# A change to a kernel

A Trainium2 kernel in raw Bass. Each change is traced through the code before it is run; then its result is given, and at the end why.

## The inputs

From the reference program:

~~~python
D_MODEL = 1024
BATCH = 1
SEQ = 256
DEPTH = 2
GRID_W = 64
CTX_LEN = 256
NA_HEADS = 8
NA_HEAD_DIM = 64
NA_WIDTH = NA_HEADS * NA_HEAD_DIM
NA_KR_MAX = 8
NA_KC = 16
SC_WIDTH = D_MODEL - NA_WIDTH
SC_CONV_W = 3
IN_WIDTH = 3 * NA_WIDTH + 3 * SC_WIDTH
CONF_CONV_W = 31
N_EXPERTS = 16
N_GROUPS = 4
EXPERTS_PER_GROUP = N_EXPERTS // N_GROUPS
TOP_K = 2
EXPERT_FF = 512
N_EVEN = (DEPTH + 1) // 2
N_ODD = DEPTH // 2
EPS = 1e-6
kernel_name = "hybrid_natten_shortconv_conformer_grouped_moe_dit"
SPLITS = [NA_WIDTH, 2 * NA_WIDTH, 3 * NA_WIDTH, 3 * NA_WIDTH + SC_WIDTH, 3 * NA_WIDTH + 2 * SC_WIDTH]
_drawn_inputs = setup_inputs
def setup_inputs(seed: int = 0) -> dict:
    key = jax.random.key(seed)
    ks = iter(jax.random.split(key, 32))
    nrm = lambda shape, s: jax.random.normal(next(ks), shape, jnp.float32) * s
    d = D_MODEL
    return {
        "x": nrm((BATCH, SEQ, d), 1.0),
        "c": nrm((BATCH, d), 1.0),
        "ctx": nrm((BATCH, CTX_LEN, d), 1.0),
        "c_ctx": nrm((d,), 1.0),
        "norm1_g": 1.0 + nrm((DEPTH, d), 0.02),
        "norm2_g": 1.0 + nrm((DEPTH, d), 0.02),
        "w_mod": nrm((DEPTH, d, 6 * d), 0.5 * d ** -0.5),
        "b_mod": nrm((DEPTH, 6 * d), 0.02),
        "na_w_in": nrm((N_EVEN, d, IN_WIDTH), d ** -0.5),
        "na_rpb": nrm((N_EVEN, NA_HEADS, 2 * NA_KR_MAX - 1, 2 * NA_KC - 1), 0.02),
        "sc_conv_w": nrm((N_EVEN, SC_CONV_W, SC_WIDTH), SC_CONV_W ** -0.5),
        "ab_w_out": nrm((N_EVEN, d, d), d ** -0.5),
        "cf_pw1_w": nrm((N_ODD, d, 2 * d), d ** -0.5),
        "cf_pw1_b": nrm((N_ODD, 2 * d), 0.02),
        "cf_dw_w": nrm((N_ODD, CONF_CONV_W, d), CONF_CONV_W ** -0.5),
        "cf_dw_b": nrm((N_ODD, d), 0.02),
        "cf_ln_g": 1.0 + nrm((N_ODD, d), 0.02),
        "cf_ln_b": nrm((N_ODD, d), 0.02),
        "cf_pw2_w": nrm((N_ODD, d, d), d ** -0.5),
        "cf_pw2_b": nrm((N_ODD, d), 0.02),
        "router_w": nrm((d, N_EXPERTS), d ** -0.5),
        "router_b": nrm((N_EXPERTS,), 0.01),
        "moe_w1": nrm((DEPTH, N_EXPERTS, d, EXPERT_FF), d ** -0.5),
        "moe_w3": nrm((DEPTH, N_EXPERTS, d, EXPERT_FF), d ** -0.5),
        "moe_w2": nrm((DEPTH, N_EXPERTS, EXPERT_FF, d), EXPERT_FF ** -0.5),
        "final_g": 1.0 + nrm((d,), 0.02),
    }
def setup_inputs(seed=0):
    import zlib
    import numpy as np
    out = dict(_drawn_inputs(seed))
    spreads = {}
    factors = {'na_rpb': 64.0,
     'cf_pw1_b': 5.407,
     'cf_ln_g': 16.992,
     'cf_ln_b': 7.218,
     'cf_pw2_b': 13.894,
     'final_g': 8.093}
    for name, (base, spread) in spreads.items():
        noise = np.random.default_rng([zlib.crc32(name.encode()), seed]).standard_normal(out[name].shape)
        drawn = base * np.exp(spread * noise) if base else spread * noise
        out[name] = __import__('jax').numpy.asarray(drawn.astype(out[name].dtype))
    for name, factor in factors.items():
        out[name] = (out[name] * factor).astype(out[name].dtype)
    return out
~~~

## The kernel

This version passes the check below. Parts that the changes do not touch are left out, as marked.

~~~python
from contextlib import ExitStack
from dataclasses import dataclass
import concourse.bass as bass
from concourse import mybir
F32 = mybir.dt.float32
F32R = mybir.dt.float32r
I32 = mybir.dt.int32
ALU = mybir.AluOpType
ACT = mybir.ActivationFunctionType
AX = mybir.AxisListType
P = 128
D = 1024
# ... lines 13 to 15 left out
NT = SEQ // P
# ... lines 17 to 26 left out
EXPERTS = 16
GROUPS = 4
PER_GROUP = EXPERTS // GROUPS
# ... lines 30 to 49 left out
C_KEY = C_STACK + QUAD
C_FULL = C_KEY + EXPERTS
C_N = C_FULL + EXPERTS
# ... lines 53 to 154 left out
        self.at = {u: n for n, u in enumerate(self.order)}
# ... lines 156 to 187 left out
def ring_plan():
    slot, before, filled = {}, {}, {}
    held, fills = [None] * RING, [0] * RING
    def put(key, s, follows=None):
        slot[key], before[key] = s, held[s] if follows is None else follows
        held[s] = key
        fills[s] += 1
        filled[key] = 16 * fills[s]
    def experts(L, raws, n_split):
# ... lines 197 to 200 left out
        for d, u in enumerate(MAIN.order):
# ... lines 202 to 205 left out
            s = min(range(low, RING), key=lambda i: MAIN.at[held[i][2]])
# ... lines 207 to 210 left out
    raws = sorted(range(RAW), key=lambda i: MAIN.at[held[i][2]])
# ... lines 212 to 219 left out
        self.L, self.i, self.sems, self.base = L, i, sems, base
# ... lines 221 to 239 left out
def program(nc, x, c, ctx, c_ctx, norm1_g, norm2_g, w_mod, b_mod, na_w_in, na_rpb, sc_conv_w, ab_w_out,
            cf_pw1_w, cf_pw1_b, cf_dw_w, cf_dw_b, cf_ln_g, cf_ln_b, cf_pw2_w, cf_pw2_b, router_w, router_b,
            moe_w1, moe_w3, moe_w2, final_g, consts, bias_scratch, mod_scratch, out):
    with ExitStack() as stack:
# ... lines 244 to 259 left out
        cst = sb("cst", [P, C_N])
# ... lines 261 to 263 left out
        rw = sb("rw", [P, KC, QUAD])
        shcol = sb("shcol", [P, 2, 4])
        shlog = sb("shlog", [P, EXPERTS])
        rb = sb("rb", [P, EXPERTS])
        stat = sb("stat", [P, 3, 4])
        flag = sb("flag", [P, 2, EXPERTS + 1], I32)
        pair = sb("pair", [P, KC, QUAD])
        room = nc.sbuf_usable_end - nc.sbuf_base - 64
        arena = nc.sbuf_base + 31 & ~31
        sb("arena", [P, room // 4])
        def at(name, shape, kb, dt=F32, base=None):
            n = 4
            for s in shape[1:]:
                n *= s
            where = (arena if base is None else base) + int(kb * 1024)
            assert base is not None or int(kb * 1024) + n <= room, (name, kb, room)
            return nc.alloc_sbuf_tensor_at(name, shape, dt, offset=where)
        raw = ring
        whi = at("whi", [P, SPL, UNIT], RAW * UNIT * 4 / 1024, F32R, base=ring_at)
        wlo = at("wlo", [P, SPL, UNIT], (RAW + SPL) * UNIT * 4 / 1024, F32R, base=ring_at)
        hThi = at("hThi", [P, 2, KC, SEQ], 0, F32R)
        hTlo = at("hTlo", [P, 2, KC, SEQ], 16, F32R)
        hx = at("hx", [P, NT, D], 32)
        hc = at("hc", [P, NT, D], 40)
        ctxt = at("ctxt", [P, NT, D], 52)
        early = at("early", [R_EARLY, P], 0)
        stage = at("stage", [R_N - R_EARLY, P], 48.5)
        early_rows = at("early_rows", [P, 2, QW], 20)
        smod = at("smod", [P, 2 * KC, 2], 68.5)
        xT = (at("xT", [P, KC, SEQ], 60), at("ctxT", [P, KC, SEQ], 0, base=mods_at))
        dwsort = at("dwsort", [STEPS, SHIFTS * D], 8, base=mods_at)
        rpbt = at("rpbt", [HEADS * 7, P], 48)
        mod_acc = (at("mod_acc0", [P, D], 64.25), at("mod_acc1", [P, D], 68.65625))
        shrow = (at("shrow0", [P, P], 0), at("shrow1", [P, P], 24.25))
        kT = at("kT", [P, 4, SEQ + CTX], 32)
        vv = at("vv", [P, 4, NA], 40)
        khi = at("khi", [P, 4, SEQ + CTX], 8, F32R)
        klo = at("klo", [P, 4, SEQ + CTX], 24, F32R)
        qhi = at("qhi", [P, 4, SEQ], 48, F32R)
        qlo = at("qlo", [P, 4, SEQ], 0, F32R, base=keep_at)
        gcT = at("gcT", [P, 4, SEQ], 52)
        ghp = at("ghp", [P, 4, SEQ + 2], 56)
        cvT = at("cvT", [P, 4, SEQ], 60.25)
        catHi = at("catHi", [P, KC, SEQ], 64.5, F32R)
        catLo = at("catLo", [P, KC, SEQ], 0, F32R, base=mods_at)
        prob = at("prob", [P, 2, 512], 52)
        bias = at("bias", [P, HEADS, NT, SEQ], 2 * D * 4 / 1024, base=mods_at)
        probT = at("probT", [P, 4, 4, P], 32)
        gated = at("gated", [P, 4, SEQ], 64.5)
        smx = sb("smx", [P, 3, 2])
        ytmp = at("ytmp", [P, 2, BLOCK], 30.5)
        htok = at("htok", [P, NT, D], 0)
        pick = at("pick", [P, NT, TURNS, 2, SLOTS], 8, F32R)
# ... lines 317 to 323 stand in the diff
        silu = at("silu", [P, 2, 2 * P], 49.5)
        spread = at("spread", [P, 2, 2, SEQ], 51.5, F32R)
        hid = at("hid", [P, 2, 2 * P], 46)
        rt = at("rt", [P, 14, NT, EXPERTS], 55.5)
        pairs = at("pairs", [P, 2, NT * GROUPS, PER_GROUP ** 2], 58)
        hidT = at("hidT", [P, 2, 2 * P], 57.5)
        junk = at("junk", [P, NT, D], 16)
        hTr = at("hTr", [P, KC, SEQ], 60)
        part = at("part", [P, NT, P], 68)
        yg = at("yg", [P, 2, HALF], 60)
        yhi = at("yhi", [P, 2, HALF], 64, F32R)
        ylo = at("ylo", [P, 2, HALF], 68, F32R)
        fThi = at("fThi", [P, KC, SEQ], 0, F32R)
        fTlo = at("fTlo", [P, KC, SEQ], 8, F32R)
        uT = at("uT", [P, KC, UPAD], 16)
        pbB = at("pbB", [P, D], 25)
        sg = at("sg", [P, 2, SEQ], 29)
        mB = at("mB", [P, SEQ], 31)
        rB = at("rB", [P, SEQ], 32)
        vB = at("vB", [P, SEQ], 33)
        dg = at("dg", [P, 2, SHIFTS, STEPS, QUAD], 34)
        urep = at("urep", [P, 3, SHIFTS, REP], 42)
        sThi = at("sThi", [P, KC, SEQ], 34, F32R)
        sTlo = at("sTlo", [P, KC, SEQ], 42, F32R)
        sT = at("sT", [P, KC, SEQ], 16)
        fh = at("fh", [P, NT, D], 45)
        cs = at("cs", [P, KC, 2, SEQ], 56)
        cT = cs[:, :, 0, :]
        ytmp2 = at("ytmp2", [P, 2, BLOCK], 8)
        ps = stack.enter_context(nc.psum_tensor("ps", [P, 8, HALF], F32))
        ident = cst[:, C_ID:C_ID + P]
        consts_in = sem("consts_in")
        early_in = sem("early_in")
        rows_in = sem("rows_in")
        x_in = sem("x_in")
        ctx_in = sem("ctx_in")
        small_in = sem("small_in")
        pw2b_in = sem("pw2b_in")
        raw_in = [sem(f"raw_in{i}") for i in range(RING)]
        w_rounded = sem("w_rounded")
        unit_done = sem("unit_done")
        tensor_unit = sem("tensor_unit")
        w_used = sem("w_used")
        mod_bias_in = sem("mod_bias_in")
        rows_clear = sem("rows_clear")
        mod_row = sem("mod_row")
        mod_summed = sem("mod_summed")
        mod_out = [sem("mod_out0"), sem("mod_out1")]
        mod_in = [sem(f"mod_in{i}") for i in range(4)]
        final_in = sem("final_in")
        ones_set = sem("ones_set")
        rows_T = sem("rows_T")
        cols_set = sem("cols_set")
# ... lines 377 to 415 left out
        vec = sem("vec")
# ... lines 417 to 419 left out
        g2_in = sem("g2_in")
# ... lines 421 to 428 left out
        flag_set = sem("flag_set")
# ... lines 430 to 447 left out
        def main_pass(L):
            return Pass(L, 0, main_sems, L)
# ... lines 450 to 470 left out
        def _(eng):
            def free(key):
                prior = BEFORE[key]
# ... lines 474 to 477 left out
                elif prior[0] == "moe":
                    main_pass(prior[1]).wait(eng, "used", MAIN.at[prior[2]] + 1)
# ... lines 480 to 508 left out
            def expert_at(L, place, known):
                if place < len(FIXED):
                    return slice(FIXED[place], FIXED[place] + 1)
                if place not in known:
                    if len(known) == 0:
                        eng.wait_ge(flag_set, 2 * L + 1)
                    known[place] = eng.value_load(flag[0:1, L, place:place + 1], min_val=0, max_val=EXPERTS - 1)
                return bass.ds(known[place], 1)
            def load_experts(L):
                p, known = main_pass(L), {}
# ... lines 519 to 521 left out
                eng.wait_ge(flag_set, 2 * L + 2)
                over = eng.value_load(flag[0:1, L, EXPERTS:EXPERTS + 1], min_val=0, max_val=1)
                with eng.If(over > 0):
                    p, known = over_pass(L), {}
                    main_pass(L).wait(eng, "used", N_UNITS)
# ... lines 527 to 559 left out
        def _(eng):
# ... lines 561 to 580 left out
            def gate_fill(v):
                eng.wait_ge(mod_out[v % 2], 16 * (v // 2))
                for half in range(2):
                    eng.dma_start(g2h[half * SLOTS:(half + 1) * SLOTS, :],
                                  mod_scratch[v, half * HALF:(half + 1) * HALF].partition_broadcast(SLOTS)).then_inc(g2_in, 16)
# ... lines 586 to 590 left out
            eng.dma_start(bias_scratch, rpbt[:].unsqueeze(1).broadcast_to([HEADS * 7, GRID_W, P])).then_inc(rpb_out, 16)
# ... lines 592 to 598 left out
            eng.dma_start(cst[:, P:], consts[:, P:]).then_inc(small_in, 16)
            eng.dma_start(rw[:, :, 0:EXPERTS], router_w.rearrange("(k p) n -> p k n", p=P)).then_inc(small_in, 16)
# ... lines 601 to 650 left out
        def _(eng):
# ... lines 652 to 780 left out
            def experts(L):
# ... lines 782 to 798 left out
                A.activation(rt[:, 0], rt[:, 8], ACT.Sigmoid).then_inc(route_act, 1)
# ... lines 800 to 845 left out
                run(main_pass(L))
                eng.wait_ge(flag_set, 2 * L + 2)
                over = eng.value_load(flag[0:1, L, EXPERTS:EXPERTS + 1], min_val=0, max_val=1)
# ... lines 849 to 861 left out
            norm(4, [xres[:, 0], xres[:, 1]], [junk[:, 0], junk[:, 1]], lambda t: main_pass(0).wait(eng, "added", MAIN.n_added - 2 + 2 * t))
# ... lines 863 to 907 left out
            norm(6, [xres[:, 0], xres[:, 1]], [junk[:, 0], junk[:, 1]],
                 lambda t: main_pass(1).wait(eng, "added", MAIN.n_added - 2 + 2 * t))
        @block.vector
        def _(eng):
            V = nc.vector
            own = [0]
            def link(ins):
                own[0] += 1
                ins.then_inc(vec, 1)
                eng.wait_ge(vec, own[0])
# ... lines 918 to 922 left out
            def mod_add(u):
# ... lines 924 to 930 left out
                if k == 0:
                    V.tensor_scalar(acc[:], raw_unit(u), pair[:, k, 0:1], None, ALU.mult).then_inc(unit_done, 1)
                else:
                    eng.wait_ge(unit_done, done_count(FIRST.index(("mod", v, k - 1))))
                    V.scalar_tensor_tensor(out=acc[:], in0=raw_unit(u), scalar=pair[:, k, 0:1], in1=acc[:],
                                           op0=ALU.mult, op1=ALU.add).then_inc(unit_done, 1)
            def mask_bias(h):
# ... lines 938 to 941 left out
                mask = cst[:, C_MASK:C_MASK + GRID_W].unsqueeze(1).broadcast_to([P, NT * ROWS, GRID_W])
                V.tensor_tensor(full, full, mask, ALU.add).then_inc(bias_masked, 1)
            def upto(k):
                while nw[0] < k:
# ... lines 946 to 952 left out
                    if nw[0] - 1 in SUM_AFTER:
                        mod_sum(SUM_AFTER[nw[0] - 1])
            def mod_sum(v):
                bank = mod_bank(v)
                if v in SUMMED:
                    eng.wait_ge(mod_summed, v - SUMMED[0] + 1)
                else:
                    eng.wait_ge(tensor_unit, KC * (v + 1 - len(SUMMED)))
                eng.wait_ge(mod_bias_in, 16 * (4 if v < 6 else 5))
                if v >= 4:
                    eng.wait_ge(mod_out[v % 2], 16 * (v // 2 - 1))
                row = mrow[:, v % 2, :]
                sums = V.tensor_tensor(row, ps[:, bank, 0:QW], bmr[:, (v - 2) % 4 if v < 6 else v - 6, :], ALU.add)
                if v in GAINS:
                    link(sums)
                    sums = V.scalar_tensor_tensor(out=row, in0=row, scalar=1.0, in1=gnr[:, GAINS.index(v), :], op0=ALU.add, op1=ALU.mult)
                sums.then_inc(mod_row, 1)
            def mean_eps(n, count):
                eng.wait_ge(squares, n)
                V.tensor_scalar(stat[:, 1, 0:count], stat[:, 0, 0:count], 1.0 / D, EPS, ALU.mult, ALU.add).then_inc(meansq, 1)
            def inv_root(n, count):
                eng.wait_ge(root, n)
                link(V.reciprocal(stat[:, 0, 0:count], stat[:, 2, 0:count]))
            def gained(dst, t, gain):
                link(V.tensor_tensor(dst[:, t, :], xres[:, t, :], gain, ALU.mult))
            def gained_tokens(t):
                V.tensor_tensor(htok[:, t, :], xres[:, t, :], gain2, ALU.mult).then_inc(gained_set, 1)
            def shift_step(L, i):
# ... lines 981 to 983 left out
                elif i == 1:
                    V.tensor_copy(shrow[L][:], ps[:, SHIFT_BANK, 2 * P:2 * P + 1].broadcast_to([P, P])).then_inc(shift_vec, 1)
                else:
                    V.tensor_copy(shlog[:], ps[:, SHIFT_BANK, 3 * P:3 * P + EXPERTS]).then_inc(shift_vec, 1)
            def modulated(dst, t, shift):
                V.scalar_tensor_tensor(out=dst[:, t, :], in0=dst[:, t, :], scalar=stat[:, 0, t:t + 1], in1=shift,
                                       op0=ALU.mult, op1=ALU.add).then_inc(h_set, 1)
            def scaled(src, dst, t, i):
                V.tensor_scalar(dst[:, t, :], src[:, t, :], stat[:, 0, i:i + 1], None, ALU.mult).then_inc(x_normed, 1)
# ... lines 993 to 996 left out
            V.tensor_scalar(stat[:, 1, 2:4], stat[:, 0, 2:4], 1.0 / D, EPS, ALU.mult, ALU.add).then_inc(meansq, 1)
            scaled(xres, hx, 1, 1)
            eng.wait_ge(root, 2)
            link(V.reciprocal(stat[:, 0, 2:4], stat[:, 2, 2:4]))
# ... lines 1001 to 1005 left out
            for b in range(2):
                half = ps[:, 2, 2 * b * P:2 * (b + 1) * P].rearrange("p (h q r) -> p q h r", h=2, q=4)[:, :, :, 0:2]
                link(V.tensor_tensor(smod[:, b * KC:(b + 1) * KC, :].rearrange("p (q h) s -> p q h s", h=2), half,
                                     cols[:, R_B + b * KC:R_B + (b + 1) * KC].rearrange("p (q h) -> p q h", h=2).unsqueeze(3)
                                     .broadcast_to([P, 4, 2, 2]), ALU.add))
            V.scalar_tensor_tensor(out=smod[:, KC:2 * KC, :], in0=smod[:, KC:2 * KC, :], scalar=1.0,
                                   in1=cols[:, R_G:R_G + KC].unsqueeze(2).broadcast_to([P, KC, 2]), op0=ALU.add, op1=ALU.mult) \
# ... lines 1013 to 1021 left out
            for k in range(KC):
                eng.wait_ge(early_rounded, 2 * k + 1)
                V.tensor_scalar(xT[0][:, k, :], xT[0][:, k, :], smod[:, KC + k, 0:1], smod[:, k, 0:1],
                                ALU.mult, ALU.add).then_inc(early_h, 1)
# ... lines 1026 to 1034 left out
            for n in range(4):
                eng.wait_ge(proj_taken, 12 + n + 1)
                V.scalar_tensor_tensor(out=qlo[:, n, :], in0=ps[:, n % 4, 0:SEQ], scalar=float(DH) ** -0.5, in1=qhi[:, n, :],
                                       op0=ALU.mult, op1=ALU.subtract).then_inc(q_rest, 1)
# ... lines 1039 to 1044 left out
            for n in range(4):
# ... lines 1046 to 1049 left out
                V.tensor_tensor(ghp[:, n, 1:SEQ + 1], ps[:, n % 4, 0:SEQ], gcT[:, n, :], ALU.mult).then_inc(proj_vec, 1)
            def bias_of(n):
# ... lines 1052 to 1055 left out
                link(V.tensor_tensor(local, local, bias[:, h, t, :], ALU.add))
                V.tensor_reduce(smx[:, 0, n % 2:n % 2 + 1], ps[:, 4 + n % 2, :], AX.X, ALU.max, negate=True).then_inc(biased, 1)
            def normalised(n):
                eng.wait_ge(exped, n + 1)
                link(V.reciprocal(smx[:, 2, n % 2:n % 2 + 1], smx[:, 1, n % 2:n % 2 + 1]))
                V.tensor_scalar(prob[:, n % 2, :], prob[:, n % 2, :], smx[:, 2, n % 2:n % 2 + 1], None, ALU.mult).then_inc(normed, 1)
# ... lines 1062 to 1064 left out
            for n in range(4):
# ... lines 1066 to 1068 left out
                for tap in range(3):
                    w = cols[:, R_CONV + 4 * tap + n:R_CONV + 4 * tap + n + 1]
                    src = ghp[:, n, tap:tap + SEQ]
                    if tap == 0:
                        link(V.tensor_scalar(cvT[:, n, :], src, w, None, ALU.mult))
                    else:
                        link(V.scalar_tensor_tensor(out=cvT[:, n, :], in0=src, scalar=w, in1=cvT[:, n, :], op0=ALU.mult, op1=ALU.add))
            for n in range(5):
                if n < 4:
                    tile_done(eng, 24 + n)
                    V.tensor_tensor(gated[:, n, :], ps[:, n % 4, 0:SEQ], cvT[:, n, :], ALU.mult).then_inc(b_set, 1)
# ... lines 1080 to 1082 left out
            for n in range(2, 16):
# ... lines 1084 to 1087 left out
                if n == 2:
                    mod_sum(4)
# ... lines 1090 to 1097 left out
            def mix(n, base, gate, tmp, extra=None):
# ... lines 1099 to 1102 left out
                if extra is not None:
                    link(V.tensor_tensor(tmp[:, n % 2, :], src, extra[:, cols_], ALU.add))
                    src = tmp[:, n % 2, :]
                link(V.tensor_tensor(tmp[:, n % 2, :], src, gate[:, cols_], ALU.mult))
                V.tensor_tensor(xres[:, t, cols_], xres[:, t, cols_], tmp[:, n % 2, :], ALU.add).then_inc(x_mixed, 1)
# ... lines 1108 to 1110 left out
            for n in range(8):
# ... lines 1112 to 1114 left out
                if n == 0:
                    mod_sum(5)
                if n == 5:
                    mod_sum(6)
# ... lines 1119 to 1122 left out
            def experts(L):
# ... lines 1124 to 1135 left out
                for t in range(NT):
                    V.scalar_tensor_tensor(out=rt[:, 8, t, :], in0=ps[:, 0, t * EXPERTS:(t + 1) * EXPERTS], scalar=stat[:, 0, t:t + 1],
                                           in1=shlog[:], op0=ALU.mult, op1=ALU.add).then_inc(logits_set, 1)
                (SCO, SEL, PAIR, GRP, EQ, W4, ONE, RANK, T1, GSEL, GATE, POS, RR, T2) = range(14)
                def r(i, n=EXPERTS):
                    return rt[:, i, :, 0:n]
                def grp(i):
                    return rt[:, i].rearrange("p t (g e) -> p t g e", e=PER_GROUP)
                def by_pair(tile):
                    return tile.rearrange("p n (i j) -> p n i j", i=PER_GROUP)
                sco = r(SCO)
                eng.wait_ge(route_act, 3 * L + 3)
                eng.wait_ge(small_in, 48)
                link(V.tensor_tensor(r(SEL), sco, rb[:].unsqueeze(1).broadcast_to([P, NT, EXPERTS]), ALU.add))
                sel = rt[:, SEL].rearrange("p t (g e) -> p (t g) e", e=PER_GROUP)
                full = [P, NT * GROUPS, PER_GROUP, PER_GROUP]
                s_i = sel.unsqueeze(3).broadcast_to(full)
                s_j = sel.unsqueeze(2).broadcast_to(full)
                q0, q1 = pairs[:, 0], pairs[:, 1]
                wide = [P, NT * GROUPS, PER_GROUP ** 2]
                off = cst[:, C_OFF:C_OFF + PER_GROUP ** 2].unsqueeze(1).broadcast_to(wide)
                low = cst[:, C_LOW:C_LOW + PER_GROUP ** 2].unsqueeze(1).broadcast_to(wide)
                gsc = rt[:, RANK].rearrange("p t n -> p (t n)")[:, 0:NT * GROUPS].rearrange("p (t g) -> p t g", t=NT)
                prio = cst[:, C_PRIO:C_PRIO + GROUPS].unsqueeze(1).broadcast_to([P, NT, GROUPS])
                link(V.tensor_tensor(by_pair(q0), s_i, s_j, ALU.add))
                link(V.tensor_tensor(q0, q0, off, ALU.add))
                link(V.tensor_reduce(rt[:, RANK].rearrange("p t n -> p (t n)")[:, 0:NT * GROUPS], q0, AX.X, ALU.max))
                link(V.tensor_reduce(r(EQ, 1), gsc, AX.X, ALU.max))
                link(V.tensor_tensor(r(W4, GROUPS), gsc, r(EQ, 1).broadcast_to([P, NT, GROUPS]), ALU.is_equal))
                link(V.tensor_tensor(r(W4, GROUPS), r(W4, GROUPS), prio, ALU.mult))
                link(V.tensor_reduce(r(EQ, 1), r(W4, GROUPS), AX.X, ALU.max))
                link(V.tensor_tensor(r(ONE, GROUPS), r(W4, GROUPS), r(EQ, 1).broadcast_to([P, NT, GROUPS]), ALU.is_equal))
                link(V.tensor_tensor(by_pair(q1), s_j, s_i, ALU.is_ge))
                link(V.tensor_tensor(q1, q1, low, ALU.mult))
                link(V.tensor_tensor(by_pair(q0), s_j, s_i, ALU.is_gt))
                link(V.tensor_tensor(q0, q0, q1, ALU.max))
                link(V.tensor_reduce(rt[:, T1].rearrange("p t (g e) -> p (t g) e", e=PER_GROUP), by_pair(q0), AX.X, ALU.add))
                link(V.tensor_scalar(r(GSEL), r(T1), 1.5, None, ALU.is_lt))
                one_b = rt[:, ONE, :, 0:GROUPS].unsqueeze(3).broadcast_to([P, NT, GROUPS, PER_GROUP])
                V.tensor_tensor(grp(GSEL), grp(GSEL), one_b, ALU.mult).then_inc(chosen, 1)
                modulated(htok, 1, mods[:, 3 * D:4 * D])
                eng.wait_ge(chosen, L + 1)
                eng.wait_ge(route_pe, 5 * L + 4)
                cnt = ps[:, BT, 0:2 * EXPERTS]
                key, rank = rt[:, RR, 0, :], rt[:, RR, 1, :]
                square = [P, EXPERTS, EXPERTS]
                both = [P, NT, EXPERTS, EXPERTS]
                number = cst[:, C_ROW:C_ROW + EXPERTS]
                link(V.scalar_tensor_tensor(out=r(POS), in0=cnt.rearrange("p (t n) -> p t n", t=NT), scalar=1.0,
                                            in1=r(GSEL), op0=ALU.add, op1=ALU.mult))
                def mark(p, i, of, half):
                    m, n = p.plan.marks[i]
                    it = p.plan.items[m]
                    cap = CAP[it.kind]
                    turns = it.turns * n
                    first = C_ROW + 1 + it.first
                    slot_no = cst[:, first:first + cap]
                    place = it.places[0]
                    if it.kind == "P":
                        dst = pick[:, :, it.turn, half, :].rearrange("p t (x c) -> p t x c", c=cap)
                        slot_no = slot_no.unsqueeze(1)
                        at_ = of[:, :, place:place + 2]
                    else:
                        dst = pick[:, :, it.turn:it.turn + turns, half, :]
                        slot_no = slot_no.rearrange("p (a c) -> p a c", c=SLOTS)
                        at_ = of[:, :, place:place + n] if of is wps else of[:, :, FIXED[0]:2 * FIXED[1] - FIXED[0]:FIXED[1] - FIXED[0]]
                    shape = list(dst.shape)
                    V.tensor_tensor(dst, slot_no.unsqueeze(1).broadcast_to(shape), at_.unsqueeze(3).broadcast_to(shape), ALU.is_equal) \
                     .then_inc(p.sem("picked"), 1)
                def mark_from(p, i, half):
                    for i in range(i, len(p.plan.marks)):
                        mark(p, i, wps, half)
                mark(main_pass(L), 0, r(POS), 0)
                eng.wait_ge(route_pe, 5 * L + 5)
                link(V.scalar_tensor_tensor(out=key, in0=ps[:, 2, 0:EXPERTS], scalar=float(EXPERTS),
                                            in1=cst[:, C_KEY:C_KEY + EXPERTS], op0=ALU.mult, op1=ALU.add))
                link(V.tensor_tensor(big[:, 0], key.unsqueeze(1).broadcast_to(square), key.unsqueeze(2).broadcast_to(square), ALU.is_gt))
                link(V.tensor_reduce(rank, big[:, 0], AX.X, ALU.add))
                link(V.tensor_tensor(order_of[:], rank.unsqueeze(1).broadcast_to(square), number.unsqueeze(2).broadcast_to(square), ALU.is_equal))
                link(V.tensor_tensor(big[:, 0], order_of[:], number.unsqueeze(1).broadcast_to(square), ALU.mult))
                link(V.tensor_reduce(rt[:, W4, 0, :], big[:, 0], AX.X, ALU.add))
                V.tensor_copy(flag[:, L, 0:EXPERTS], rt[:, W4, 0, :]).then_inc(flag_set, 1)
                def sorted_of(dst, src):
                    link(V.tensor_tensor(big[:], order_of[:].unsqueeze(1).broadcast_to(both), src.unsqueeze(2).broadcast_to(both), ALU.mult))
# ... lines 1220 to 1242 stand in the diff
                        it = plan.items[m]
                        for a in range(it.turns):
                            p.wait(eng, "silu_set", it.turn + a + 1)
                            V.tensor_tensor(hid[:, a, :], silu[:, a, :], ps[:, BW[a], 2 * P:4 * P], ALU.mult).then_inc(p.sem("hid_set"), 1)
                    def y_scale(m):
                        it = plan.items[m]
                        p.wait(eng, "used", plan.at[m, "w2", 3, len(it.places) - 1] + 1)
                        for a in range(it.turns):
                            V.tensor_tensor(yg[:, a, :], ps[:, BY[a], :], g2h, ALU.mult).then_inc(p.sem("y_set"), 1)
                    def y_remainder(m):
                        it = plan.items[m]
                        for a in range(it.turns):
                            p.wait(eng, "y_rounded", it.turn + a + 1)
                            V.tensor_tensor(ylo[:, a, :], yg[:, a, :], yhi[:, a, :], ALU.subtract).then_inc(p.sem("y_rest"), 1)
                    def add(m, i):
                        it = plan.items[m]
                        x, t = it.subs[i]
                        place = it.places[x]
                        p.wait(eng, "spread_out", plan.sub_at[m] + i + 1)
                        for half in range(2):
                            dst = xres[:, t, half * HALF:(half + 1) * HALF]
# ... lines 1264 to 1269 stand in the diff
                            late = SPREAD_AT[plan.items[m - 2].kind]
                            for i in range(len(late)):
                                if late[i] < 8:
# ... lines 1273 to 1278 stand in the diff
                                    add(m - 2, i)
                    p.wait(eng, "added", plan.n_added)
                run(main_pass(L))
                eng.wait_ge(flag_set, 2 * L + 2)
                over = eng.value_load(flag[0:1, L, EXPERTS:EXPERTS + 1], min_val=0, max_val=1)
                with eng.If(over > 0):
                    for half in range(2):
                        mark_from(over_pass(L), 0, half)
                    run(over_pass(L))
                with eng.Else():
                    eng.nop()
                eng.end_ifs()
            experts(0)
            second = [(u, SECOND_W + i) for i, u in enumerate(SECOND_AT)]
            def rest_second(k):
                while second and second[0][1] - SECOND_W < k:
                    u, n = second.pop(0)
                    rest_dense(u, n)
            mod_filled(eng, 7)
            gained(fh, 0, mods[:, D:2 * D])
            mean_eps(8, 2)
            gained(fh, 1, mods[:, D:2 * D])
            inv_root(4, 2)
            mod_filled(eng, 6)
            for t in range(NT):
                modulated(fh, t, mods[:, 0:D])
            for t in range(NT):
                rest_second(t + 1)
                for a in range(2):
                    n = 12 + 2 * t + a
                    eng.wait_ge(hT_rounded, n - 12 + 1)
                    hi = fThi[:, 4 * a:4 * a + 4, t * P:(t + 1) * P]
                    lo = fTlo[:, 4 * a:4 * a + 4, t * P:(t + 1) * P]
                    V.tensor_tensor(lo, ps[:, 2 * t + a, :].rearrange("p (k n) -> p k n", k=4), hi, ALU.subtract).then_inc(hT_rest, 1)
            rest_second(6)
            link(V.memset(uT[:, :, 0:PAD], 0.0))
            link(V.memset(uT[:, :, PAD + SEQ:], 0.0))
            mod_sum(8)
            eng.wait_ge(cols_set, 4)
            link(V.memset(wq[P - QUAD:P, :, STEPS - 1:STEPS], 0.0))
            def stack(ch):
                if ch >= 2:
                    eng.wait_ge(diag_used, ch - 1)
                full = [P, SHIFTS, STEPS, QUAD]
                one = cst[:, C_STACK:C_STACK + QUAD].unsqueeze(1).unsqueeze(1).broadcast_to(full)
                V.tensor_tensor(dg[:, ch % 2], one, wq[:, SHIFTS * ch:SHIFTS * (ch + 1), :].unsqueeze(3).broadcast_to(full), ALU.mult) \
                 .then_inc(diag_set, 1)
            for j in range(4):
                for m in range(2):
                    ch = 2 * j + m
                    eng.wait_ge(proj_taken, 20 + ch + 1)
                    V.scalar_tensor_tensor(out=uT[:, ch, PAD:PAD + SEQ], in0=ps[:, ch, 0:SEQ],
                                           scalar=cols[:, R_PW1 + ch:R_PW1 + ch + 1], in1=sg[:, ch % 2, :],
                                           op0=ALU.add, op1=ALU.mult).then_inc(gate_set, 1)
# ... lines 1333 to 1338 left out
            link(V.tensor_scalar(mB[:], total, 1.0 / D, None, ALU.mult))
            link(V.scalar_tensor_tensor(out=vB[:], in0=total, scalar=-1.0 / D, in1=mB[:], op0=ALU.mult, op1=ALU.mult))
            link(V.scalar_tensor_tensor(out=vB[:], in0=squared, scalar=1.0 / D, in1=vB[:], op0=ALU.mult, op1=ALU.add))
            V.tensor_scalar(vB[:], vB[:], 0.0, EPS, ALU.max, ALU.add).then_inc(centred, 1)
            for q in range(4):
                link(V.tensor_tensor(cT[:, 2 * q:2 * q + 2, :], cT[:, 2 * q:2 * q + 2, :],
                                     mB[:].unsqueeze(1).broadcast_to(wide), ALU.subtract))
            eng.wait_ge(root, 5)
            link(V.reciprocal(vB[:], rB[:]))
            for q in range(4):
                V.tensor_tensor(cT[:, 2 * q:2 * q + 2, :], cT[:, 2 * q:2 * q + 2, :],
                                vB[:].unsqueeze(1).broadcast_to(wide), ALU.mult).then_inc(centred, 1)
# ... lines 1351 to 1354 left out
            mod_sum(9)
            eng.wait_ge(pw2b_in, 16)
            mod_filled(eng, 8)
            for n in range(8):
# ... lines 1359 to 1363 left out
                if n == 1:
                    mod_sum(10)
# ... lines 1366 to 1373 left out
            for t in range(NT):
                V.scalar_tensor_tensor(out=fh[:, t, :], in0=xres[:, t, :], scalar=stat[:, 0, t:t + 1], in1=mods[:, 0:D],
                                       op0=ALU.mult, op1=ALU.mult).then_inc(out_set, 1)
        @block.tensor
        def _(eng):
# ... lines 1379 to 1404 left out
            T.transpose(ps[:, 4, 0:R_EARLY], early[:], cst[0:R_EARLY, C_ID:C_ID + R_EARLY]).then_inc(rows_T, 1)
# ... lines 1406 to 1413 left out
            T.transpose(ps[:, 5, 0:R_N - R_EARLY], stage[:], cst[0:R_N - R_EARLY, C_ID:C_ID + R_N - R_EARLY]).then_inc(rows_T, 1)
# ... lines 1415 to 1543 left out
            def shift_step(L, i):
# ... lines 1545 to 1555 left out
                else:
                    eng.wait_ge(shift_vec, 3 * L + 2)
                    ins = T.matmul(ps[:, SHIFT_BANK, 3 * P:3 * P + EXPERTS], shrow[L][:], cst[:, C_STACK:C_STACK + EXPERTS],
# ... lines 1559 to 1631 left out
            def idle_products(n):
                for _ in range(n):
                    T.matmul(ps[:, 3, :], ident, cst[:, C_ROW:C_ROW + HALF], start=True, stop=True)
            def experts(L):
# ... lines 1636 to 1660 left out
                for t in range(NT):
                    ins = T.matmul(ps[:, 0, t * EXPERTS:(t + 1) * EXPERTS], part[:, t, :], cst[:, C_STACK:C_STACK + EXPERTS],
# ... lines 1663 to 1667 left out
                one = rt[:, 9, :, :]
                n = EXPERTS
                T.matmul(ps[:, BT, 0:2 * n].rearrange("p (t n) -> p t n", t=2), cst[:, C_TRI:C_TRI + P], one, start=True, stop=False)
# ... lines 1671 to 1674 left out
                def run(p):
# ... lines 1676 to 1746 left out
                                p.wait(eng, "g_taken", ready[0] - 1 + s // 2)
                            elif s == 0:
                                p.wait(eng, "g_taken", ready[it.batch])
                            name, q = ("w1", "w3")[s // 4], s % 4
                            c0 = s // 4 * 2 * P
                            units = [(m, name, q, x) for x in range(len(it.places))]
                            for u in units:
                                p.landed(eng, u)
                            for kk in range(2):
                                k = 2 * q + kk
                                for a in range(it.turns):
                                    for half in range(2):
                                        for x, u in enumerate(units):
                                            lo = half * SLOTS + x * width
                                            w0 = kk * FF + half * 2 * P
                                            o = off + a * SLOTS + x * width
                                            ins = T.matmul(ps[lo:lo + width, BW[a], c0:c0 + 2 * P], tile[:, k, o:o + width],
                                                           raw[:, p.slot(u), w0:w0 + 2 * P],
                                                           start=(q == 0 and kk == 0), stop=(q == 3 and kk == 1))
                            ins.then_inc(p.sem("used"), len(units))
                    def third(m):
                        it = plan.items[m]
                        width = SLOTS // len(it.places)
                        p.wait(eng, "hidT_set", it.turn + it.turns)
                        if m:
                            p.wait(eng, "y_set", it.turn)
                        for q in range(4):
                            if m < plan.n - 1:
                                between(m + 1, 8 + q)
                            elif q >= 2:
                                spread_one(m - 1, q - 2)
                            units = [(m, "w2", q, x) for x in range(len(it.places))]
                            for u in units:
                                p.landed(eng, u)
                            for a in range(it.turns):
                                for half in range(2):
                                    for x, u in enumerate(units):
                                        lo = half * SLOTS + x * width
                                        o = q % 2 * P + q // 2 * SLOTS + x * width
                                        ins = T.matmul(ps[lo:lo + width, BY[a], :], hidT[:, a, o:o + width],
                                                       raw[:, p.slot(u), half * HALF:(half + 1) * HALF], start=(q == 0), stop=(q == 3))
                            ins.then_inc(p.sem("used"), len(units))
                    ready = {}
                    p.wait(eng, "picked", plan.picked[0])
                    eng.wait_ge(h_set, 4 * L + 2)
                    gather(0, 0, 4, BG)
                    ready[0] = gather(0, 4, 4, BT)
                    for m in range(plan.n):
                        if m:
                            hid_turned(m - 1)
                        if m in plan.gather_in:
                            p.wait(eng, "picked", plan.picked[plan.gather_in[m]])
                            eng.wait_ge(ht_rest, 2 * (L + 1))
# ... lines 1800 to 1806 stand in the diff
                    between(m, 2)
                    third(m - 1)
                    spread_one(m - 1, 0)
                    spread_one(m - 1, 1)
                    p.wait(eng, "added", plan.n_added - 4)
                run(main_pass(L))
                eng.wait_ge(flag_set, 2 * L + 2)
                over = eng.value_load(flag[0:1, L, EXPERTS:EXPERTS + 1], min_val=0, max_val=1)
                with eng.If(over > 0):
                    main_pass(L).wait(eng, "added", MAIN.n_added)
                    run(over_pass(L))
                with eng.Else():
                    eng.nop()
                eng.end_ifs()
            experts(0)
            mods_before(SECOND_U + SECOND.index(("mod", 9, 0)), 6)
            eng.wait_ge(taps_in, 16 * 2 * SHIFTS)
            for g in range(D // QUAD):
                ins = T.transpose(ps[:, 5, g * STEPS:(g + 1) * STEPS], dwsort[:, g * P:(g + 1) * P], cst[0:STEPS, C_ID:C_ID + STEPS])
            ins.then_inc(rows_T, 1)
            for t in range(NT):
                eng.wait_ge(h_set, 2 + t + 1)
                for a in range(2):
                    for k in range(4):
                        ins = T.transpose(ps[:, 2 * t + a, k * P:(k + 1) * P], fh[:, t, (4 * a + k) * P:(4 * a + k + 1) * P], ident)
                    ins.then_inc(h_T, 1)
                mods_before(SECOND_U + SECOND.index(("mod", 9, 0)), 2)
            def wpart2(n0, k, part, c0, width):
                tile = (whi, wlo)[part]
                return dense(tile, n0 + k // 4)[:, k % 4, c0:c0 + width]
            def conv(ch):
                for copied in (rep_in, rep_soft):
                    eng.wait_ge(copied[ch % 3], 16 * SHIFTS ** 2 // 2 * (ch // 3 + 1))
                eng.wait_ge(diag_set, ch + 1)
                for j in range(STEPS):
                    for g in range(SHIFTS):
                        ins = T.matmul(ps[g * QUAD:(g + 1) * QUAD, ch, 0:SEQ], dg[:, ch % 2, g, j, :],
                                       urep[:, ch % 3, g, SHIFTS * j:SHIFTS * j + SEQ], start=(j == 0), stop=(j == STEPS - 1))
                ins.then_inc(diag_used, 1)
            def channel_sums(ch):
                eng.wait_ge(conv_set, 2 * ch + 2)
                ins = T.matmul(ps[:, 0, :], ones[:], cs[:, ch].rearrange("p a n -> p (a n)"), start=(ch == 0), stop=(ch == KC - 1))
                if ch == KC - 1:
                    ins.then_inc(ln_sum, 1)
            done_n = SECOND_W
            for j in range(4):
                if j == 2:
                    eng.wait_ge(mod_row, 7)
                    eng.wait_ge(cols_set, 4)
                for part_i in range(2):
                    for m in range(2):
                        dst = ps[:, 2 * j + m, part_i * SEQ:(part_i + 1) * SEQ]
                        for k in range(KC):
# ... lines 1860 to 1936 left out
def shape_constants():
# ... lines 1938 to 1948 left out
    k[:, C_KEY:C_KEY + EXPERTS] = EXPERTS - 1 - np.arange(EXPERTS)
    for it in MAIN.items:
        for place in it.places:
            k[:, C_FULL + place] = EXPERTS * CAP[it.kind] + EXPERTS - 0.5
    for place, expert in enumerate(FIXED):
        k[:, C_KEY + expert] += FIXED_KEY[place]
        k[:, C_FULL + place] += FIXED_KEY[place]
# ... lines 1956 to 1977 left out
~~~

## The check

Each version is built for the chip and then run in the instruction-level simulator with its race detector on. The run must end, and the outputs must be finite and agree with the reference within bounds. A version can fail by a data race, a semaphore race, a deadlock, NaN or inf, wrong values, a read of memory that it has not written, or a refusal by the build. The simulator fills memory that was never written with NaN and refuses most reads of bytes that still belong to an earlier tile.

## Change 1, to the kernel above

~~~diff
--- before.py
+++ after.py
@@ -317,7 +317,7 @@
         xg = at("xg", [P, 2, KC, BATCH_MAX], 26)
         hthi = at("hthi", [P, NT, D], 38, F32R)
         htlo = at("htlo", [P, NT, D], 0, F32R)
-        big = at("big", [P, NT, EXPERTS, EXPERTS], 46)
+        big = at("big", [P, NT, EXPERTS, EXPERTS], 69)
         order_of = at("order_of", [P, EXPERTS, EXPERTS], 48)
         gs = at("gs", [P, NT, EXPERTS], 49)
         wps = at("wps", [P, NT, EXPERTS], 49.125)
@@ -1220,23 +1220,23 @@
                     link(V.tensor_reduce(dst, big[:], AX.X, ALU.add))
                 sorted_of(wps[:], r(POS))
                 mark_from(main_pass(L), 1, 0)
-                link(V.tensor_tensor(r(T1), r(GSEL), sco, ALU.mult))
-                link(V.tensor_reduce(r(T2, 1), r(T1), AX.X, ALU.add))
-                link(V.reciprocal(r(EQ, 1), r(T2, 1)))
-                link(V.tensor_tensor(r(GATE), r(T1), r(EQ, 1).broadcast_to([P, NT, EXPERTS]), ALU.mult))
-                sorted_of(gs[:], r(GATE))
-                mark_from(main_pass(L), 0, 1)
                 main_pass(L).wait(eng, "g_made", 2)
                 for t in range(NT):
                     eng.wait_ge(ht_rounded, 2 * L + t + 1)
                     V.tensor_tensor(htlo[:, t, :], htok[:, t, :], hthi[:, t, :], ALU.subtract).then_inc(ht_rest, 1)
-                mod_sum((7, 11)[L])
-                link(V.tensor_tensor(big[:, 0], order_of[:], key.unsqueeze(1).broadcast_to(square), ALU.mult))
-                link(V.tensor_reduce(rt[:, W4, 0, :], big[:, 0], AX.X, ALU.add))
-                link(V.tensor_tensor(rt[:, W4, 1, :], rt[:, W4, 0, :], cst[:, C_FULL:C_FULL + EXPERTS], ALU.is_gt))
-                link(V.tensor_reduce(rt[:, T2, 0, 0:1], rt[:, W4, 1, :], AX.X, ALU.max))
-                V.tensor_copy(flag[:, L, EXPERTS:EXPERTS + 1], rt[:, T2, 0, 0:1]).then_inc(flag_set, 1)
-                eng.wait_ge(g2_in, 32 * (L + 1))
+                mark_from(main_pass(L), 0, 1)
+                def behind_first():
+                    link(V.tensor_tensor(r(T1), r(GSEL), sco, ALU.mult))
+                    link(V.tensor_reduce(r(T2, 1), r(T1), AX.X, ALU.add))
+                    link(V.reciprocal(r(EQ, 1), r(T2, 1)))
+                    link(V.tensor_tensor(r(GATE), r(T1), r(EQ, 1).broadcast_to([P, NT, EXPERTS]), ALU.mult))
+                    sorted_of(gs[:], r(GATE))
+                    mod_sum((7, 11)[L])
+                    link(V.tensor_tensor(big[:, 0], order_of[:], key.unsqueeze(1).broadcast_to(square), ALU.mult))
+                    link(V.tensor_reduce(rt[:, W4, 0, :], big[:, 0], AX.X, ALU.add))
+                    link(V.tensor_tensor(rt[:, W4, 1, :], rt[:, W4, 0, :], cst[:, C_FULL:C_FULL + EXPERTS], ALU.is_gt))
+                    link(V.tensor_reduce(rt[:, T2, 0, 0:1], rt[:, W4, 1, :], AX.X, ALU.max))
+                    V.tensor_copy(flag[:, L, EXPERTS:EXPERTS + 1], rt[:, T2, 0, 0:1]).then_inc(flag_set, 1)
                 def run(p):
                     plan = p.plan
                     def hid_mul(m):
@@ -1264,6 +1264,8 @@
                             V.scalar_tensor_tensor(out=dst, in0=ps[:, plan.spread_banks(m, i)[half], :], scalar=gs[:, t, place:place + 1],
                                                    in1=dst, op0=ALU.mult, op1=ALU.add).then_inc(p.sem("added"), 1)
                     for m in range(plan.n + 2):
+                        if m == 2:
+                            eng.wait_ge(g2_in, 32 * (L + 1))
                         if m >= 2:
                             y_scale(m - 2)
                             y_remainder(m - 2)
@@ -1273,6 +1275,8 @@
                                     add(m - 2, i)
                         if m < plan.n:
                             hid_mul(m)
+                        if m == 0 and p.i == 0:
+                            behind_first()
                         if m >= 2:
                             for i in range(len(late)):
                                 if late[i] >= 8:
@@ -1800,7 +1804,7 @@
                         first_two(m)
                         if m:
                             third(m - 1)
-                        else:
+                        if m == 1:
                             eng.wait_ge(mod_row, (6, 10)[L])
                     m = plan.n
                     hid_turned(m - 1)
~~~

### Trace

1. The hunks, in order.
- `big` moves from 46 to 69 KB of the arena.
- The vector stream now runs `wait g_made 2`, the two `htlo` subtractions and `mark_from(main_pass(L), 0, 1)`. The gate work, `mod_sum((7, 11)[L])` and the second flag go into `behind_first()`. The `g2_in` wait leaves this place.
- In `run`, `g2_in >= 32 * (L + 1)` is awaited at m == 2.
- `behind_first()` is called after `hid_mul(0)` when `p.i == 0`.
- On the tensor queue, the `mod_row >= (6, 10)[L]` wait moves from after `first_two(0)` to after `third(0)`.

2. Space of `big`. Its size is 2*16*16*4 = 2048 bytes, so it covers 69 to 71. `mod_acc1` needs 68.65625 + 4 = 72.65625 KB and passes its assertion, so 71 fits.

3. Who shares 69..71?
- `part` is 2*128*4 = 1 KB, 68..69, and touches nothing. `hTr` is 60..68 and `yhi` is 64..68. `ylo` is 68..72 and overlaps.
- `ylo` is first written by `y_remainder(0)` at m == 2 on the vector queue. The last read of `big` is in `behind_first` at m == 0, a reduce that is linked, so its completion is waited for.
- In L = 1, `big` is rewritten after `p.wait(eng, "added", plan.n_added)`. The adds read the PSUM result of matmuls that read `ylo`, so those reads are over.
- `catHi` (64.5..72.5) and `cs` (56..72) are older tenants. Their tensor reads precede the projection results that the `mix` code consumes on this same queue before `experts`. `mod_acc1` shares bytes with `catHi` and is older still.

4. Why the move is needed: `hid` is 46..48, and `hid_mul(0)` now writes it before the last uses of `big`. With the old address those would collide; with 69 they do not. `order_of` (48..49), `gs` (49), `wps` (49.125), `silu` (49.5..51.5), `spread` (51.5..55.5) and `rt` (55.5..57.25) stay clear of `hid`. `hidT` starts at 57.5, above `rt`. It does overlap `pairs` at 58, but `behind_first` never reads `pairs`. GSEL, sco, `key` and `order_of` therefore still hold their values.

5. Does waiting for `g_made` 2 before the half-1 marks stall? `g_made` follows the two gathers, which need `plan.picked[0]` and `h_set`. The early `mark(main_pass(L), 0, r(POS), 0)` exists to release gather 0, and all half-0 marks are issued before the wait. The gather body and `plan.picked` are left out. The FFN uses `half` only to place output rows, with both halves taking the same `xg` columns, so half 1 is a duplicate for the spread side. No cycle shows.

6. Values of the half-1 marks: `mark_from` passes `wps`, which `sorted_of(wps[:], r(POS))` has filled with linked instructions. They do not use `gs`. The order of increments of `picked` is unchanged: half 0, then half 1.

7. `ht_rest` used to come after the half-1 marks and now comes before them. Could a spread transpose have leaned on it? The spread's own wait is left out. In the over pass the marks have no `htlo` behind them, so the same tensor code must be covered there by `picked` or by a later vector signal. In the main pass all marks still stand in front of `hid_mul(0)`. This does not yield a failure.

8. `gs`: first read in `add(0, i)` at m == 2. It is written by `sorted_of(gs[:], r(GATE))` at m == 0, linked. The over pass skips `behind_first` but runs after the main pass, so `gs` is filled.

9. `g2_in`: the first reader of `g2h` is `y_scale(0)` at m == 2, and the wait stands right before it. For L = 1, `gate_fill(11)` waits `mod_out[1] >= 16*5 = 80`, which includes row 11. `mod_sum(11)` is issued at m == 0, so row 11 can leave before m == 2. In the over pass the value is already reached.

10. Cycle between tensor and vector queues.
- Vector: `hid_mul(0)` waits `silu_set`, which needs `first_two(0)`; then `behind_first` raises `mod_row`.
- Tensor: `first_two(0)`, `hid_turned(0)` needing `hid_set`, `first_two(1)`, `third(0)`, then `mod_row`.
- `third(0)` needs `hidT_set` and weights, with no `y_set` wait at m = 0. Nothing there waits for m == 1 on the vector side, so the queues advance.
- `mod_sum(11)` waits `mod_out[1] >= 64`, rows 3, 5, 7, 9, all earlier. Whether the activation queue waits for row 6 before its silu is in left-out lines.

11. Flags: `flag_set` reaches 2L+1 early as before. The loader awaits 2L+2 only after the main pass loads, and the `over` readers come after `run(main_pass(L))`. The second increment now comes at m == 0 of that run, after only item 0's weights are needed, so it is in time.

12. Bank of `mod_sum((7, 11)[L])`. The count agrees: rows 2 to 7 give 6, rows 8 to 11 give 10. The wait protects the vector's read of `ps[:, mod_bank(v), ...]`. Before the change, the gathers (`BG`, `BT`) and `first_two(0)` (`BW`) ran ahead of it, so the mod bank is none that they write. Newly ahead of it are `hid_turned(0)`, `first_two(1)` and `third(0)`, the last writing `BY`. `third(0)` is ordered only after `hid_mul(0)`, not after `mod_sum`. If `mod_bank(7)` or `mod_bank(11)` were in `BY`, it would be a race; the Trainium skill's PSUM page says two engines on one bank and quadrant collide even at different addresses.

13. Can the bank be pinned down? `mod_bank`, `BY` and `spread_banks` are left out. The placement after `third(0)` and before the first `spread_one` of item 0 fits a mod bank that only spreads reuse. The printed lines neither prove nor refute it.

14. `mod_sum` operands: one PSUM input and one SBUF input, then an SBUF-only step linked in between. Legal as before. `behind_first` adds no new operand type.

15. Weighing: addresses, gates, flags and `g2h` all close on printed lines. The riskiest new access is the `mod_sum` read of its bank while `third(0)` may run. The moved `mod_row` wait closes it for the spread banks only. No printed line makes it a collision, so the forecast is a pass, with a PSUM race as the main alternative.

Verdict before the run: it passes the check (chance of passing: 69 in 100).

### Result

The version passed the check. It also gave the right result on a Trainium2 chip.

## Why change 1 passed

A near version failed with a data race:

~~~text
RaceCondition: Single-core race (core 0)
WRITE(big_89) without proper synchronization with prior op READ(hid_95) which is PE instruction #1381, but this WRITE is only synchronized with PE instructions through #1380.
Prior Instruction I-8434 :  PE Matmult wait:S[moe_hid_set]>=1 out=[dt.float32@ps_set+3072:[[4096, 128], [1, 128]]] in=[dt.float32@cst_set:[[932, 128], [1, 128]], dt.float32@hid_95_set:[[512, 128], [1, 128]]] start_tensor_calc=True stop_tensor_calc=True is_transpose=True tile_size=(128, 128) tile_position=(0, 0) 
[cut]
~~~

From that version to this one:

~~~diff
--- before.py
+++ after.py
@@ -318,5 +318,5 @@
         hthi = at("hthi", [P, NT, D], 38, F32R)
         htlo = at("htlo", [P, NT, D], 0, F32R)
-        big = at("big", [P, NT, EXPERTS, EXPERTS], 46)
+        big = at("big", [P, NT, EXPERTS, EXPERTS], 69)
         order_of = at("order_of", [P, EXPERTS, EXPERTS], 48)
         gs = at("gs", [P, NT, EXPERTS], 49)
~~~

The weakest place is the scratch tile `big`. `behind_first()` runs after `hid_mul(0)`, so `sorted_of(gs[:], r(GATE))` and the second flag write `big` when `hid` already holds item 0's product. `hid` is `at("hid", [P, 2, 2 * P], 46)`, 2048 bytes, 46 to 48 KB. At its old address `big`, also 2048 bytes, covers exactly those bytes.

The near version differs only in that address, and its message names the pair: `WRITE(big_89)` against `READ(hid_95)`, PE instruction #1381, a transpose that waited for `moe_hid_set` >= 1. The write is known to be ordered only through PE #1380. Likely it is the first product in `sorted_of`, since no vector wait between `hid_mul(0)` and it covers the transpose.

`big = at("big", [P, NT, EXPERTS, EXPERTS], 69)` puts it at 69 to 71 KB. There the same-phase tenant is `ylo`, 68 to 72 KB, written only by `y_remainder`, first for item 0 at m == 2. That follows the linked last reduce of `big` on the same queue. In layer 1 the final `added` wait of layer 0 precedes the next write of `big`. The rule comes from the message and the code's addresses.

The trace in hindsight. The forecast was right. Step 4 decided it: it placed `hid` at 46 to 48 KB and named the collision at the old address; step 3 closed the new neighbour `ylo`.

Step 5 is false in "The FFN uses `half` only to place output rows": `half` also selects weight columns, through `w0 = kk * FF + half * 2 * P` and `raw[:, p.slot(u), half * HALF:(half + 1) * HALF]`.

Steps 5 and 7 rested on left-out gather and spread lines. Steps 12 and 13 left open `mod_bank` against `BY`. The pass shows no race reported there; it does not print the bank. The chip run gave the right result, which is one run and no proof of the ordering.

To carry over. When work that uses a scratch tile is moved behind the first write of another tile, compare their byte ranges for the new lifetime. Then find what orders the first overlapping write after the other tile's last read, on other engines too.
